# A change to a kernel

A Trainium2 kernel in Tile. Each change is traced through the code before it is run; then its result is given, and at the end why.

## The inputs

From the reference program:

~~~python
D_MODEL = 1024
BATCH = 1
SEQ = 2048
DEPTH = 1
D_MIX = D_MODEL
HEAD_DIM = 64
ATTN_WIDTH = D_MIX // 2
ATTN_HEADS = ATTN_WIDTH // HEAD_DIM
CONV_DIM = D_MIX - ATTN_WIDTH
CONV_GROUPS = 8
CONV_K = 3
D_FF = 2816
BLOCK_Q = 128
EPS = 1e-6
N_MOD = 6
IN_SPLITS = (ATTN_WIDTH, 2 * ATTN_WIDTH, 3 * ATTN_WIDTH, 3 * ATTN_WIDTH + ATTN_HEADS,
             3 * ATTN_WIDTH + ATTN_HEADS + CONV_DIM, 3 * ATTN_WIDTH + ATTN_HEADS + 2 * CONV_DIM)
D_IN = 3 * ATTN_WIDTH + ATTN_HEADS + 3 * CONV_DIM
kernel_name = "hymba_fox_shortconv_convffn_adaln"
_drawn_inputs = setup_inputs
def setup_inputs(seed: int = 0) -> dict:
    key = jax.random.key(seed)
    ks = jax.random.split(key, 16)
    f32 = jnp.float32
    nrm = lambda k, shape, std: jax.random.normal(k, shape, f32) * std
    return {
        "x": nrm(ks[0], (BATCH, SEQ, D_MODEL), 1.0),
        "c": nrm(ks[1], (BATCH, D_MODEL), 1.0),
        "w_ada": nrm(ks[2], (DEPTH, D_MODEL, N_MOD * D_MODEL), 0.5 * D_MODEL ** -0.5),
        "b_ada": nrm(ks[3], (DEPTH, N_MOD * D_MODEL), 0.02),
        "norm1_g": 1.0 + nrm(ks[4], (DEPTH, D_MODEL), 0.02),
        "w_in": nrm(ks[5], (DEPTH, D_MODEL, D_IN), D_MODEL ** -0.5),
        "b_forget": jax.random.uniform(ks[6], (DEPTH, ATTN_HEADS), f32, 1.0, 4.0),
        "q_norm_g": 1.0 + nrm(ks[7], (DEPTH, HEAD_DIM), 0.02),
        "k_norm_g": 1.0 + nrm(ks[8], (DEPTH, HEAD_DIM), 0.02),
        "conv_mix_w": nrm(ks[9], (DEPTH, CONV_K, CONV_DIM), CONV_K ** -0.5),
        "w_out": nrm(ks[10], (DEPTH, D_MIX, D_MODEL), D_MIX ** -0.5),
        "norm2_g": 1.0 + nrm(ks[11], (DEPTH, D_MODEL), 0.02),
        "w_up": nrm(ks[12], (DEPTH, D_MODEL, 2 * D_FF), D_MODEL ** -0.5),
        "ffn_conv_w": nrm(ks[13], (DEPTH, CONV_K, 2 * D_FF), CONV_K ** -0.5),
        "w_down": nrm(ks[14], (DEPTH, D_FF, D_MODEL), D_FF ** -0.5),
    }
def setup_inputs(seed=0):
    import zlib
    import numpy as np
    out = dict(_drawn_inputs(seed))
    spreads = {}
    factors = {'norm1_g': 6.038,
     'q_norm_g': 200.0,
     'k_norm_g': 200.0,
     'norm2_g': 63.172,
     'b_forget': 57.136}
    for name, (base, spread) in spreads.items():
        noise = np.random.default_rng([zlib.crc32(name.encode()), seed]).standard_normal(out[name].shape)
        drawn = base * np.exp(spread * noise) if base else spread * noise
        out[name] = __import__('jax').numpy.asarray(drawn.astype(out[name].dtype))
    for name, factor in factors.items():
        out[name] = (out[name] * factor).astype(out[name].dtype)
    return out
~~~

## The kernel

This version passes the check below. Parts that the changes do not touch are left out, as marked.

~~~python
from contextlib import ExitStack
from itertools import chain
import concourse.bass as bass
import concourse.tile as tile
from concourse import mybir
from concourse.masks import make_identity
from concourse._compat import with_exitstack
F32 = mybir.dt.float32
F32R = mybir.dt.float32r
F16 = mybir.dt.float16
BF16 = mybir.dt.bfloat16
I32 = mybir.dt.int32
AF = mybir.ActivationFunctionType
ALU = mybir.AluOpType
AX = mybir.AxisListType
PSUM = bass.MemoryType.PSUM
DRAM = bass.MemoryType.DRAM
P = 128
S = 2048
D = 1024
H = 8
DH = 64
AW = 512
CD = 512
DFF = 2816
NT = S // P
KD = D // P
NPAIR = DFF // P
NJ = NPAIR // 2
EPS = 1e-6
NEG = -1.0e38
LN_PS = 9.704060527839234
WU = (NT + 1) * P
WB = 9
LEAD = 1
GROUP = 2
MID = 7
HS = 1.0
LINES = 528
NTEMP = 7
# ... lines 41 to 60 left out
):
    nc = tc.nc
    V, A, G, T = nc.vector, nc.scalar, nc.gpsimd, nc.tensor
# ... lines 64 to 66 left out
    const = ctx.enter_context(tc.tile_pool(name="const", bufs=1))
    edge = ctx.enter_context(tc.tile_pool(name="edge", bufs=1, side="right"))
    edge.tile([P, 120], F32, name="edge")
    dram = ctx.enter_context(tc.tile_pool(name="dram", bufs=1, space=DRAM))
    q_hi = dram.tile([P, 4, S], F16, name="q_hi")
    q_lo = dram.tile([P, 4, S], F16, name="q_lo")
    k_hi = dram.tile([P, 4, S], F16, name="k_hi")
    k_lo = dram.tile([P, 4, S], F16, name="k_lo")
    v_sc = dram.tile([S, AW], F32, name="v_sc")
    v16_sc = dram.tile([4, S, 2, P], F16, name="v16_sc")
    nf_sc = dram.tile([H, S], F32, name="nf_sc")
    m_at = [dram.tile([P, S], F32, name=f"m_at{i}") for i in range(4)]
    m_cv = [dram.tile([P, S], F32, name=f"m_cv{i}") for i in range(4)]
    x1_sc = [dram.tile([P, D], F32, name=f"x1_sc{i}") for i in range(NT)]
    y_op = {n: [dram.tile([P, D], F32, name=f"y_{n}_{j}") for j in range(NJ)] for n in ("b11", "b21", "b22", "t1", "t2", "t3", "t4")}
    w_sc = [dram.tile([P, 2 * D], F32, name=f"w_sc{j}") for j in range(NJ)]
    up_sc = [dram.tile([P, 7 * D], F16, name=f"up_sc{i}") for i in range(NPAIR)]
    ident = const.tile([P, P], F32, name="ident")
    make_identity(nc, ident)
    ident_b = const.tile([P, P], BF16, name="ident_b")
    V.tensor_copy(ident_b, ident)
    ones = const.tile([P, P], F32, name="ones")
    V.memset(ones, 1.0)
    maskb = const.tile([P, P], BF16, name="maskb")
    V.memset(maskb, 0.0)
    G.affine_select(out=maskb, in_=maskb, pattern=[[-1, P]], compare_op=ALU.is_ge, fill=NEG, base=0, channel_multiplier=1)
    cst = const.tile([P, P], F32, name="cst")
    g2n = const.tile([P, KD], F32, name="g2n")
    fcw = const.tile([P, 132], F32, name="fcw")
    a1 = const.tile([P, KD], F32, name="a1")
    sh1 = const.tile([P, KD], F32, name="sh1")
    a2 = const.tile([P, KD], F32, name="a2")
    sh2 = const.tile([P, KD], F32, name="sh2")
    cact = const.tile([P, KD], F32, name="cact")
    gq = const.tile([P, 2], F32, name="gq")
    qk = cst[:, 96:102]
    rg = cst[:, 104:112]
    gates = const.tile([P, 2 * D], F32, name="gates")
    halo = const.tile([P, 2 * NPAIR, 2], F32, name="halo")
    G.memset(halo, 0.0)
    bf_b = const.tile([P, H], F32, name="bf_b")
    fg = const.tile([P, H, NT], F32, name="fg")
    vmax = const.tile([P, NT], F32, name="vmax")
    vs = const.tile([P, 1], F32, name="vs")
    vi = const.tile([P, 1], F32, name="vi")
    def rsqrt_steps(pool, v, n, tag):
        b = pool.tile([P, 16], I32, tag=tag + "b", name=tag + "b")[:, 0:n]
        y = pool.tile([P, 16], F32, tag=tag + "y", name=tag + "y")[:, 0:n]
        t = pool.tile([P, 16], F32, tag=tag + "t", name=tag + "t")[:, 0:n]
        yield V.tensor_scalar(b, v.bitcast(I32), 1, None, op0=ALU.logical_shift_right)
        yield V.tensor_scalar(y.bitcast(I32), b, -1.0, 1597463007.0, op0=ALU.mult, op1=ALU.add)
        yield V.tensor_scalar(v, v, -0.5, None, op0=ALU.mult)
        for it in range(3):
            yield V.tensor_tensor(t, y, y, op=ALU.mult)
            yield V.tensor_tensor(t, t, v, op=ALU.mult)
            yield V.scalar_tensor_tensor(v if it == 2 else y, t, 1.5, y, op0=ALU.add, op1=ALU.mult)
    def rsqrt(*args):
        for _ in rsqrt_steps(*args):
            pass
    def pool_copy(dst, src):
        G.tensor_scalar(dst, src, 1.0, 0.0, op0=ALU.mult, op1=ALU.add)
    K = tc.keep_in_program_order
    def mm3(acc, ah, al, bh, bl, first, last, pin=True):
        for a, b, st, sp in ((ah, bh, first, False), (ah, bl, False, False), (al, bh, False, last)):
            ins = T.matmul(acc, lhsT=a, rhs=b, start=st, stop=sp)
            if pin:
                K(ins)
    st = ExitStack()
    end = ctx.enter_context(ExitStack())
    with ExitStack() as ph:
        wpool = ph.enter_context(tc.tile_pool(name="wpool", bufs=8))
        ps_t = ph.enter_context(tc.tile_pool(name="ps_t", bufs=2, space=PSUM))
        ps_m = ph.enter_context(tc.tile_pool(name="ps_m", bufs=6, space=PSUM))
        h_hi = [[None] * 4 for _ in range(KD)]
        h_lo = [[None] * 4 for _ in range(KD)]
        def alloc_h(pool, chunks):
            for k in range(KD):
                for i in chunks:
                    t = pool.tile([P, 1024], F16, name=f"h{k}_{i}")
                    h_hi[k][i], h_lo[k][i] = t[:, 0:512], t[:, 512:1024]
        scales = wpool.tile([P, 8], F32, name="scales", bufs=1)
        rh = scales[:, 0:1]
        def power_of_two(pool, m, s, top):
            n = m.shape[1]
            pt = pool.tile([P, 512], F32, tag="tr", name="pt")
# ... lines 152 to 156 left out
            pt = pool.tile([P, 512], F32, tag="tr", name="pt")
# ... lines 158 to 163 left out
        def unscale(rw, both, inv):
            V.tensor_tensor(both, rw, rh, op=ALU.mult)
            V.reciprocal(inv, both)
        junk_w = wpool.tile([P, LINES], BF16, name="junk_w", bufs=1)
        def weigh(raw, n, at):
            A.activation(junk_w[:, 0:n], raw, AF.Abs, accum_out=at)
        def scaled_split(pair, raw, scale):
            hi, lo = pair
            A.activation(hi, raw, AF.Copy, scale=scale)
            V.scalar_tensor_tensor(lo, raw, scale, hi, op0=ALU.mult, op1=ALU.subtract)
        def weight_group(srcs, shape, tag, at_once=1):
            n = len(srcs)
            g = wpool.tile([P, 16], F32, tag="group", name="group", bufs=3)
# ... lines 177 to 179 left out
            def steps():
                for src in srcs:
                    raws.append(wpool.tile([P, LINES], F32, tag="wr", name="wr")[:, 0:512])
# ... lines 183 to 197 left out
                for n, raw in enumerate(raws, 1):
                    t = wpool.tile([P, 2 * LINES], F16, tag=tag, name=tag)
# ... lines 200 to 207 left out
        def columns_of(col, tag):
            return weight_group([w_in[k * P : (k + 1) * P, col : col + AW] for k in range(KD)], [P, AW], tag)
        def conv_group(j):
            return weight_group(
                [
                    w_in[hf * 512 : (hf + 1) * 512, col + j * P : col + (j + 1) * P].rearrange("(k p) n -> p k n", p=P)
                    for col in (3 * AW + H, 3 * AW + H + 2 * CD, 3 * AW + H + CD) for hf in range(2)
                ],
                [P, 4, P], ("wh", "wl")[j % 2], 2 if j else 1,
            )
        with ExitStack() as pa:
            ap = pa.enter_context(tc.tile_pool(name="ap", bufs=1, side="right"))
            wap = tc.tile_pool(name="wap", bufs=4)
            wap_pool = wap.__enter__()
            sm = ap.tile([P, P], F32, name="sm")
            sm2 = ap.tile([P, P], F32, name="sm2")
            sm3 = ap.tile([P, P], F32, name="sm3")
# ... lines 225 to 231 left out
            hap = tc.tile_pool(name="ha", bufs=1, side="right")
            ha = hap.__enter__()
            hf0 = [ha.tile([P, 512], F32, name=f"hf{k}") for k in range(KD)]
            h0 = [[ha.tile([P, 512], F32R, name=f"h{e}{k}") for e in "hl"] for k in range(KD)]
            wsum = ap.tile([P, KD], F32, name="wsum")
            wv16 = []
            def load_x(ch):
                for i in range(4 * ch, 4 * ch + 4):
                    x_t.append(ap.tile([P, D], F32, tag="x", name="x_t", bufs=8))
                    nc.sync.dma_start(x_t[i], x[i * P : (i + 1) * P, :])
            load_x(0)
            pt = ps_t.tile([P, 512], F32, tag="tr", name="pt")
# ... lines 244 to 246 left out
            ce = ap.tile([P, KD], F32, name="ce")
# ... lines 248 to 251 left out
            bg = ap.tile([P, KD], F32, name="bg")
            V.scalar_tensor_tensor(bg, cst[:, KD : 2 * KD], 1.0, cst[:, 48:56], op0=ALU.add, op1=ALU.mult)
            wv, rv = [], []
            def modulation(j, other=()):
                other = iter(other)
                pmod = ps_t.tile([P, 512], F32, tag="tr", name="pmod")
                wa = wap_pool.tile([P, KD, 2 * P], F32, tag="wa", name="wa")
# ... lines 259 to 263 left out
                raw = wpool.tile([P, LINES], F32, tag="wr", name="wvr")[:, 0 : AW + H]
                rv.append(raw)
                nc.sync.dma_start(raw, w_in[j * P : (j + 1) * P, 2 * AW : 3 * AW + H])
                acc = [wap_pool.tile([P, 2 * P], F32, tag=f"mo{e}", name="acc", bufs=2) for e in range(2)]
# ... lines 268 to 289 left out
                hi, lo = [wpool.tile([P, LINES], F32R, tag=t, name=t)[:, 0 : AW + H] for t in ("wh", "wl")]
# ... lines 291 to 294 left out
            def normalize(ch):
                ss = ap.tile([P, 16], F32, tag="ss", name="ss", bufs=2)[:, 0:4]
                for t in range(4):
                    i = ch * 4 + t
                    junk = ap.tile([P, D], BF16, tag="junk", name="junk")
# ... lines 300 to 308 left out
            def transpose_in(ch, k):
                pt = ps_t.tile([P, 512], F32, tag="tr", name="pt")
                for t in range(4):
                    K(T.transpose(pt[:, t * P : (t + 1) * P], x_t[ch * 4 + t][:, k * P : (k + 1) * P], ident))
                hf32 = ap.tile([P, 512], F32, tag="hf", name="hf32", bufs=2) if ch else hf0[k]
                K(A.activation(hf32, pt, AF.Identity, bias=sh1[:, k : k + 1], scale=a1[:, k : k + 1]))
                if ch:
                    pool_copy(h_hi[k][ch], hf32)
                    K(V.tensor_tensor(h_lo[k][ch], hf32, h_hi[k][ch], op=ALU.subtract))
                    return
                K(A.activation(h0[k][0], hf32, AF.Copy))
                return lambda: K(V.tensor_tensor(h0[k][1], hf32, h0[k][0].bitcast(F32), op=ALU.subtract))
            def value_products(pv, ch, t, k):
                ah, al = [h[:, t * P : (t + 1) * P] for h in ((h_hi[k][ch], h_lo[k][ch]) if ch else h0[k])]
                for n in range(2):
                    bh, bl = [w[:, n * 260 : (n + 1) * 260] for w in (wv16 if ch else wv)[k]]
                    mm3(pv[n][:, 0:260], ah, al, bh, bl, k == 0, k == KD - 1)
# ... lines 326 to 328 left out
            def first_scales():
                t, u = [ap.tile([P, KD], F32, tag=n, name="abs") for n in ("abs_a", "abs_s")]
# ... lines 331 to 345 left out
                for k in range(KD):
                    t = ap.tile([P, 2 * LINES], F16, tag="wv", name="wv16", bufs=8)
# ... lines 348 to 354 left out
            def pin(norms):
                for ins in norms:
                    K(ins)
            early = [[ps_m.tile([P, 512], F32, tag="mm", name="pv") for _ in range(2)] for _ in range(3)]
# ... lines 359 to 381 left out
            alloc_h(ph.enter_context(tc.tile_pool(name="hb", bufs=1)), (0, 1))
# ... lines 383 to 393 left out
            for ch in range(4):
# ... lines 395 to 398 left out
                for t in range(4):
# ... lines 400 to 404 left out
                    else:
                        pv = [ps_m.tile([P, 512], F32, tag="mm", name="pv") for _ in range(2)]
# ... lines 407 to 417 left out
                    vt = ap.tile([P, AW], F32, tag="vt", name="vt", bufs=2)
# ... lines 419 to 427 left out
                    if i == 5:
                        hap.__exit__(None, None, None)
                        alloc_h(ph.enter_context(tc.tile_pool(name="hc", bufs=1)), (2, 3))
# ... lines 431 to 436 left out
            pt = ps_t.tile([P, 512], F32, tag="tr", name="pt")
# ... lines 438 to 445 left out
        bp = ph.enter_context(tc.tile_pool(name="bp", bufs=2))
        loads = tc.tile_pool(name="lp", bufs=1, side="right")
# ... lines 448 to 450 left out
        e_ = bp.tile(n, F32, tag="e_", name="e_", bufs=1)
        s_ = bp.tile(n, F32, tag="s_", name="s_", bufs=1)
        p_ = bp.tile(n, F32, tag="p_", name="p_", bufs=1)
        V.tensor_scalar(e_, f2, -1.0, None, op0=ALU.mult)
        V.tensor_tensor(e_, e_, f2, op=ALU.max)
        A.activation(e_, e_, AF.Exp, scale=-1.0)
        V.tensor_scalar(s_, e_, 2.0, None, op0=ALU.add)
        V.reciprocal(s_, s_)
        V.tensor_tensor(s_, s_, e_, op=ALU.mult)
        V.tensor_tensor(e_, s_, s_, op=ALU.mult)
# ... lines 461 to 463 left out
        V.scalar_tensor_tensor(p_, p_, 1.0, s_, op0=ALU.add, op1=ALU.mult)
        V.tensor_scalar(e_, f2, 0.0, None, op0=ALU.min)
        V.scalar_tensor_tensor(f2, p_, -2.0, e_, op0=ALU.mult, op1=ALU.add)
        tri = bp.tile(n, F32, tag="p_", name="tri", bufs=1)
        G.affine_select(out=tri, in_=ones, pattern=[[1, P]], compare_op=ALU.is_ge, fill=0.0, base=0, channel_multiplier=-1)
        blk = bp.tile([P, H, NT], F32, tag="s_", name="blk", bufs=1)
# ... lines 470 to 480 left out
        cum = bp.tile(n, F32, tag="e_", name="cum", bufs=1)
        def running_sum():
            pc = ps_t.tile([P, 512], F32, tag="tr", name="pc")
            K(T.matmul(pc[:, 0:P], lhsT=f2, rhs=tri, start=True, stop=True))
            V.tensor_copy(cum, pc[:, 0:P])
        def running_offset():
            po = ps_t.tile([P, 512], F32, tag="tr", name="po")
            K(T.matmul(po[:, 0:1], lhsT=blk.rearrange("p h t -> p (h t)"), rhs=cum[:, P - 1 : P], start=True, stop=True))
            off = bp.tile([P, 1], F32, name="off", bufs=1)
            V.tensor_copy(off, po[:, 0:1])
            V.tensor_scalar(cum, cum, off, -1.0, op0=ALU.add, op1=ALU.mult)
            V.tensor_scalar(cum, cum, qk[:, 3:4], None, op0=ALU.mult)
            nc.scalar.dma_start(nf_sc.rearrange("h (t k) -> (h t) k", k=P), cum)
        gm = bp.tile([2, 2], F32, name="gm", bufs=1)
        def largest_gains():
            pt = ps_t.tile([P, 512], F32, tag="tr", name="pt")
            K(T.transpose(pt[0:2, 0:P], gq, ident))
            V.tensor_reduce(gm[:, 0:1], pt[0:2, 0:P], axis=AX.X, op=ALU.max, apply_absolute_value=True)
            V.tensor_scalar(gm, ident[0:2, 0:2], gm[:, 0:1], 8.0, op0=ALU.mult, op1=ALU.mult)
        def gain_scales():
            pt = ps_t.tile([P, 512], F32, tag="tr", name="pt")
# ... lines 502 to 512 left out
        vr = bp.tile([1, 1], F32, name="vr", bufs=1)
        def largest_value():
            vm = bp.tile([P, 1], F32, name="vm", bufs=1)
            V.tensor_reduce(vm, vmax, axis=AX.X, op=ALU.max)
            pt = ps_t.tile([P, 512], F32, tag="tr", name="pt")
            K(T.transpose(pt[0:1, 0:P], vm, ident))
            V.tensor_reduce(vr, pt[0:1, 0:P], axis=AX.X, op=ALU.max)
        def value_scale():
            pt = ps_t.tile([P, 512], F32, tag="tr", name="pt")
            K(T.matmul(pt[:, 0:1], lhsT=ones[0:1, :], rhs=vr, start=True, stop=True))
            V.tensor_scalar(vs, pt[:, 0:1], 1.0e-30, None, op0=ALU.max)
            V.tensor_scalar(vs.bitcast(I32), vs.bitcast(I32), 0x7F800000, None, op0=ALU.bitwise_and)
            V.reciprocal(vs, vs)
            V.tensor_scalar(vs.bitcast(I32), vs.bitcast(I32), 0x7F800000, None, op0=ALU.bitwise_and)
            V.tensor_scalar(vs, vs, 16384.0, None, op0=ALU.mult)
            V.reciprocal(vi, vs)
        def value_tile(i):
            vt = bp.tile([P, AW], F32, tag="tf", name="vt")
            nc.sync.dma_start(vt, v_sc[i * P : (i + 1) * P, :])
            def split():
                vo = bp.tile([P, H, P], F16, tag="th", name="vo")
                v3 = vt.rearrange("p (h d) -> p h d", d=DH)
                A.activation(vo[:, :, 0:DH], v3, AF.Copy, scale=vs)
                V.scalar_tensor_tensor(vo[:, :, DH:P], v3, vs, vo[:, :, 0:DH], op0=ALU.mult, op1=ALU.subtract)
                nc.sync.dma_start(
                    v16_sc[:, i * P : (i + 1) * P, :, :].rearrange("r p a d -> p r a d"),
                    vo.rearrange("p (r a) d -> p r a d", a=2),
                )
            return split
        splits = []
        def value_tiles(i):
            if splits:
                splits.pop()()
            if i < NT:
                splits.append(value_tile(i))
        def project(w, units, col, gain, dst_hi, dst_lo, hooks, lull, group):
            def finish(i, qn):
                pt = ps_t.tile([P, 512], F32, tag="tr", name="pt")
# ... lines 551 to 554 left out
                tf = bp.tile([P, 512], F32, tag="tf", name="tf")
                th = bp.tile([P, 512], F16, tag="th", name="th")
                tl = bp.tile([P, 512], F16, tag="tl", name="tl")
# ... lines 558 to 563 left out
            for i in range(NT):
                ch, t = divmod(i, 4)
                acc = ps_m.tile([P, 512], F32, tag="mm", name="acc")
# ... lines 567 to 575 left out
                sq = bp.tile([P, 512], F32, tag="z", name="sq")
                A.activation(sq, acc, AF.Square)
                r = bp.tile([P, 16], F32, tag="r", name="r")[:, 0:H]
# ... lines 579 to 581 left out
                qn = bp.tile([P, H, DH], F32, tag="qn", name="qn", bufs=4)
# ... lines 583 to 590 left out
            def finish_last():
                finish(*normed.pop(0))
                if col == 0 and not normed:
                    value_tiles(NT)
            return finish_last
        def load_ada(m):
            col, q = (3, 4, 2, 5)[m // 4] * D, m % 4
            wms = [lp.tile([P, 256], F32, tag="wm", name="wm", bufs=16) for _ in range(KD)]
            for k, wm in enumerate(wms):
                nc.sync.dma_start(wm, w_ada[k * P : (k + 1) * P, col + q * 256 : col + (q + 1) * 256])
            return col, q, wms
        def modulate(col, q, wms):
            acc = bp.tile([P, 256], F32, tag="mo", name="mo", bufs=2)
# ... lines 604 to 608 left out
            def columns():
                pm = ps_t.tile([P, 512], F32, tag="tr", name="pm")
# ... lines 611 to 622 left out
            def rows():
                o = (0 if col == 2 * D else D) + q * 256
                pm = ps_t.tile([P, 512], F32, tag="tr", name="pm")
                K(T.matmul(pm[:, 0:256], lhsT=ones, rhs=acc, start=True, stop=True))
                V.tensor_tensor(gates[:, o : o + 256], pm[:, 0:256], gates[:, o : o + 256], op=ALU.add)
            return columns if col in (3 * D, 4 * D) else rows
        pieces, ahead = [], []
        def piece():
            if pieces:
                pieces.pop(0)()
            if ahead:
                pieces.append(modulate(*ahead.pop(0)))
            if taken[1] < 16:
                ahead.append(load_ada(taken[1]))
                taken[1] += 1
        taken = [0, 0]
        l1 = bp.tile([P, 88], F32, name="l1", bufs=1)
        up_tiles, seen = [], [0]
        def magnitudes():
            while len(up_tiles) == 3 or seen[0] == 88 and up_tiles:
                n, t = up_tiles.pop(0)
                K(A.activation(t, t, AF.Abs, accum_out=l1[:, n : n + 1]))
            if seen[0] < 88:
                n = seen[0]
                t = lp.tile([P, 512], F32, tag="wx", name="wx", bufs=4)
                k, i = divmod(n, 11)
                K(nc.sync.dma_start(t, w_up[k * P : (k + 1) * P, i * 512 : (i + 1) * 512]))
                up_tiles.append((n, t))
                seen[0] += 1
        def down_sums():
            todo = []
            def load(j):
                ab = [lp.tile([P, D], F32, tag="wd", name="wd", bufs=4) for _ in range(2)]
                for e, w in enumerate(ab):
                    K(nc.sync.dma_start(w, w_down[(2 * j + e) * P : (2 * j + e + 1) * P, :]))
                todo.append(ab)
            def keep(j, n, src0, src1, op):
                t = lp.tile([P, 512], F32, tag="ws", name="ws", bufs=6)
                K(V.tensor_tensor(t, src0, src1, op=op))
                kept.append(lambda: K(nc.sync.dma_start(w_sc[j][:, n * 512 : (n + 1) * 512], t)))
                return t
# ... lines 664 to 684 left out
        def up_scales():
            m = bp.tile([P, 2], F32, name="m", bufs=1)
            t, u = [bp.tile([P, KD], F32, tag=n, name="abs", bufs=1) for n in ("p_", "s_")]
# ... lines 688 to 694 left out
            pt = ps_t.tile([P, 512], F32, tag="tr", name="pt")
# ... lines 696 to 699 left out
            pt = ps_t.tile([P, 512], F32, tag="tr", name="pt")
# ... lines 701 to 717 left out
        def load_head(h):
# ... lines 719 to 722 left out
            for tag, srcs in (("kh", (k_hi,)), ("qs", (q_hi, q_lo)), ("kl", (k_lo,))):
                t = sp.tile([P, S], F16, tag=tag, name=tag)
# ... lines 725 to 727 left out
            t = sp.tile([P, S], F32, tag="nf", name="nf")
# ... lines 729 to 732 left out
        for j in range(4):
# ... lines 734 to 738 left out
            for ch in range(4):
                if j == 3 and ch == 2:
                    loads.__exit__(None, None, None)
                    sp = st.enter_context(tc.tile_pool(name="sp", bufs=2, side="right"))
# ... lines 743 to 746 left out
                for name in ("x", "c", "b"):
                    pr[name] = ps_m.tile([P, 512], F32, tag="mm", name="pr")
# ... lines 749 to 758 left out
                z = bp.tile([P, LINES], F32, tag="z", name="z")[:, 0:514]
# ... lines 760 to 772 left out
                bt = bp.tile([P, 512], F32, tag="qn", name="bt", bufs=4)
                A.activation(bt, pr["b"], AF.Copy, scale=inv)
                y = bp.tile([P, 512], F32, tag="tf", name="y")
# ... lines 776 to 782 left out
    fb = end.enter_context(tc.tile_pool(name="fb", bufs=1))
    rim = fb.tile([P, 32], F32, name="rim")
    sums, om, osc, oinv = rim[:, 0:16], rim[:, 16:18], rim[:, 18:20], rim[:, 20:21]
    def raw_tile():
        return fq.tile([P, 1024], F32, tag="raw", name="raw", bufs=4)
    def pair_tiles():
        return (
            fq.tile([P, 1024], F32R, tag="hi", name="hi", bufs=4),
            fq.tile([P, 1024], F32R, tag="lo", name="lo", bufs=4),
        )
    def halves(tiles):
        return [[t[:, n * 512 : (n + 1) * 512] for t in tiles] for n in range(2)]
    order = (4, 5, 6, 7, 0, 1, 2, 3)
    wo, kept, src, wp, mp = {}, {}, {}, {}, {}
    def load_out(n):
        hf, k = n // 8, order[n % 8]
        n0 = hf * 512
        wo[k, hf] = t = fb.tile([P, 512], F32, tag=f"wo{k}{hf}", name="wo")
        K(nc.sync.dma_start(t, w_out[k * P : (k + 1) * P, n0 : n0 + 512]))
        if n == 0:
            wo["junk"] = fb.tile([P, 1024], BF16, tag="src7", name="junk")
        return (
            lambda: K(G.tensor_tensor(t, t, gates[:, n0 : n0 + 512], op=ALU.mult)),
            lambda: K(A.activation(wo["junk"][:, 0:512], t, AF.Abs, accum_out=sums[:, n : n + 1])),
        )
    def out_scales(pool):
        K(V.tensor_reduce(om[:, 0:1], vmax, axis=AX.X, op=ALU.max))
        K(V.scalar_tensor_tensor(om[:, 0:1], vi, 32768.0, om[:, 0:1], op0=ALU.mult, op1=ALU.max))
        K(V.tensor_reduce(om[:, 1:2], sums, axis=AX.X, op=ALU.max))
        yield
        gm = rim[0:2, 22:24]
        pt = pool.tile([P, 512], F32, tag="x", name="pt")
        K(T.transpose(pt[0:2, 0:P], om, ident))
        K(V.tensor_reduce(gm[:, 0:1], pt[0:2, 0:P], axis=AX.X, op=ALU.max))
        K(V.tensor_scalar(gm, ident[0:2, 0:2], gm[:, 0:1], None, op0=ALU.mult))
        yield
        pt = pool.tile([P, 512], F32, tag="x", name="pt")
        K(T.matmul(pt[:, 0:2], lhsT=ones[0:2, :], rhs=gm, start=True, stop=True))
        bits = osc.bitcast(I32)
        K(V.tensor_scalar(osc, pt[:, 0:2], 2.0**-40, 2.0**60, op0=ALU.max, op1=ALU.min))
        K(V.tensor_scalar(bits, bits, 0x7F800000, None, op0=ALU.bitwise_and))
        K(V.reciprocal(osc, osc))
        K(V.tensor_scalar(bits, bits, 0x7F800000, None, op0=ALU.bitwise_and))
        K(V.tensor_scalar(osc, osc, 16384.0, None, op0=ALU.mult))
        K(V.tensor_tensor(oinv, osc[:, 0:1], osc[:, 1:2], op=ALU.mult))
        K(V.reciprocal(oinv, oinv))
        yield
    def load_mixed(Q, i):
        k, cols = order[i], slice(Q * 512, (Q + 1) * 512)
        src[Q, k] = fb.tile([P, 512], F32, tag=f"src{i}", name="src")
        K(nc.sync.dma_start(src[Q, k], m_at[k][:, cols] if k < 4 else m_cv[k - 4][:, cols]))
    def scaled_pair(tile, raw, scale):
        hi, lo = tile[:, 0:512], tile[:, 512:1024]
        K(A.activation(hi, raw, AF.Copy, scale=scale))
        K(V.scalar_tensor_tensor(lo, raw, scale, hi, op0=ALU.mult, op1=ALU.subtract))
        return hi, lo
    def prepare(Q, hf, i):
        k = order[i]
        if Q == 0:
            if i % 2 == 0:
                wp["two"] = fq.tile([P, 2048], F16, tag=("hi", "lo")[hf], name="wp", bufs=4)
            n0 = i % 2 * 1024
            wp[k, hf] = scaled_pair(wp["two"][:, n0 : n0 + 1024], wo[k, hf], osc[:, 1:2])
        if hf == 0:
            mp[Q, k] = scaled_pair(fb.tile([P, 1024], F16, tag=f"wo{k}{Q % 2}", name="mp"), src[Q, k], osc[:, 0:1])
            if Q < 3:
                load_mixed(Q + 1, i)
    def mixed():
        todo = [(Q, hf, i) for Q in range(4) for hf in range(2) for i in range(8)]
        prepare(*todo[0])
        ready = 1
        yield
        for n, (Q, hf, i) in enumerate(todo):
            n0, k = hf * 512, order[i]
            rows = [slice((Q * 4 + t) * P, (Q * 4 + t + 1) * P) for t in range(4)]
            while ready < min(n + (3 if n < 14 else 5), 64):
                prepare(*todo[ready])
                ready += 1
            if hf == 0 and i == 2:
                if Q < 3:
                    kept[Q] = [wide_temp()[:, 0:D] if Q == 1 else raw_tile() for _ in range(4)]
                    for xp, r in zip(kept[Q], rows):
                        K(nc.sync.dma_start(xp, x[r, :]))
            if Q == 3 and i == 2:
                kept[3] = [fb.tile([P, 512], F32, tag=f"src{4 * hf + t}", name="x_q") for t in range(4)]
                for xp, r in zip(kept[3], rows):
                    K(nc.sync.dma_start(xp, x[r, n0 : n0 + 512]))
            if i == 0:
                acc = [ps_d.tile([P, 512], F32, tag="d", name="acc") for _ in range(4)]
            if i != 6:
                for t in range(4):
                    for e in (i,) if i < 7 else (6, 7):
                        a, b = [m[:, t * P : (t + 1) * P] for m in mp[Q, order[e]]]
                        mm3(acc[t], a, b, *wp[order[e], hf], e == 0, e == 7)
            if i == 7:
                for t in range(4):
                    xp = kept[Q][t][:, n0 : n0 + 512] if Q < 3 else kept[Q][t]
                    K(V.scalar_tensor_tensor(xp, acc[t], oinv, xp, op0=ALU.mult, op1=ALU.add))
                    if Q == 3:
                        G.dma_start(x1_sc[Q * 4 + t][:, n0 : n0 + 512], xp)
                    elif hf:
                        G.dma_start(x1_sc[Q * 4 + t], kept[Q][t])
            yield
    with ExitStack() as ph:
        cs = ph.enter_context(tc.tile_pool(name="cs", bufs=6))
        cp = ph.enter_context(tc.tile_pool(name="cp", bufs=2))
        ps_s = st.enter_context(tc.tile_pool(name="ps_s", bufs=4, space=PSUM, side="right"))
        ps_x = ph.enter_context(tc.tile_pool(name="ps_x", bufs=3, space=PSUM))
        ps_o = ph.enter_context(tc.tile_pool(name="ps_o", bufs=1, space=PSUM))
        def load_values(pr):
            v16 = cp.tile([P, NT, 2, P], F16, tag="v16", name="v16")
            nc.sync.dma_start(v16, v16_sc[pr].rearrange("(t p) a d -> p t a d", p=P))
            return v16
        v16 = [load_values(0)]
        ring = ps_o.tile([P, 512], F32, name="po").rearrange("p (a b d) -> p a b d", b=2, d=DH)
# ... lines 898 to 910 left out
        def product(g):
            if len(products) > g:
                return
            while len(products) < min(g + GROUP, len(chunks)):
# ... lines 915 to 917 left out
                ps = ps_s.tile([P, 512], F32, tag="s", name="ps")
# ... lines 919 to 924 left out
        def scores(un):
            nf = heads[un["h"]][3]
            un["s"] = s_t = cs.tile([P, WU], F32, tag="s", name="s_t", bufs=3)
            mx = cs.tile([P, 4, 4], F32, tag="mx", name="mx")[:, 0:2, :]
            un["l"] = cs.tile([P, 2], F32, tag="l", name="l", bufs=12)
# ... lines 930 to 948 left out
        def weights(un):
            s_t = un["s"]
            nb = cs.tile([P, 2], F32, tag="nb", name="nb")
            K(A.activation(nb, un["mx"], AF.Copy, scale=qk[:, 5:6], bias=LN_PS))
            for p, (_, n, b0) in enumerate(un["parts"]):
                cols = s_t[:, b0 * P : (b0 + n) * P]
                K(A.activation(cols, cols, AF.Exp, bias=nb[:, p : p + 1], scale=qk[:, 4:5], accum_out=un["l"][:, p : p + 1]))
                yield
            un["wide"] = wide = cp.tile([P, 2, WU - WB * P], F16, tag="wide", name="wide", bufs=3)
        def turn(un):
            s_t = un["s"]
            near = cp.tile([P, 2, WB, P], F16, tag="near", name="near", bufs=3)
            far = cp.tile([P, 2, NT + 1 - WB, P], F16, tag="far", name="far", bufs=3)
# ... lines 962 to 967 left out
            def blocks(b0):
                nb = min(4, WB - b0)
                pt = ps_x.tile([P, 512], F32, tag="x", name="pt")
                for b in range(nb):
                    K(T.transpose(pt[:, b * P : (b + 1) * P], s_t[:, (b0 + b) * P : (b0 + b + 1) * P], ident))
                th, tl = [near[:, a, b0 : b0 + nb, :].rearrange("p b n -> p (b n)") for a in range(2)]
                K(A.activation(th, pt[:, 0 : nb * P], AF.Copy))
                late.append((tl, pt[:, 0 : nb * P], th))
            def rest():
                tl, pt, th = late.pop(0)
                K(V.tensor_tensor(tl, pt, th, op=ALU.subtract))
# ... lines 979 to 1013 left out
        def divide(un):
            h, u, po2 = un["h"], un["u"], rings[0]
            o = un["at"][:, NT - 1 - u : u - 1 if u else None : 2 * u + 1 - NT, (h % 2) * DH : (h % 2 + 1) * DH]
            K(V.tensor_tensor(o, po2, un["l"].unsqueeze(2).broadcast_to([P, 2, DH]), op=ALU.mult))
        def divide_early(un):
            for _ in range(4):
                yield
            if un["u"] >= 6:
                divide(un)
        def store(at, pr, chs):
            for ch in chs:
                pt = ps_x.tile([P, 512], F32, tag="x", name="pt")
                for t in range(4):
                    K(T.transpose(pt[:, t * P : (t + 1) * P], at[:, ch * 4 + t, :], ident))
                if pr < 3:
                    tm = fb.tile([P, 512], F32, tag=f"src{ch}", name="tm")
                else:
                    tm = cp.tile([P, 1024], F32, tag="wide", name="tm", bufs=3)[:, 0:512]
                K(A.activation(tm, pt, AF.Copy, scale=vi))
                nc.sync.dma_start(m_at[pr][:, ch * 512 : (ch + 1) * 512], tm)
                yield
        units = []
        slow = []
        gated = []
        nu = NT // 2
        for s in range(H * nu + 8):
            h, u = divmod(s, nu)
            run = []
            if h < H:
                if u == 0:
# ... lines 1044 to 1046 left out
                    if h % 2 == 0:
                        if h:
                            v16.append(load_values(h // 2))
                        at = cp.tile([P, NT, P], F32, tag="at", name="at")
                elif h + 1 < H:
                    steps[u - 1]()
                units.append({"h": h, "u": u, "at": at})
            for back, stage in ((1, weights), (0, scores), (4, divide_early), (2, turn), (4, values)):
                if 0 <= s - back < H * nu:
                    run.append(stage(units[s - back]))
            if s >= 16 and s % 16 in (0, 4):
                slow.append(store(units[s - 5]["at"], (s - 16) // 16, (0, 3) if s % 16 == 0 else (1, 2)))
            if s % 2 == 0 and 28 <= s < 60:
                gated.append(load_out((s - 28) // 2))
            if (H - 1) * nu <= s < H * nu - 1:
                load_mixed(0, s - (H - 1) * nu)
            if s == 61:
                slow.append(out_scales(ps_x))
            if s == H * nu:
                st.close()
                fq = end.enter_context(tc.tile_pool(name="fq", bufs=2, side="right"))
                ps_d = end.enter_context(tc.tile_pool(name="ps_d", bufs=4, space=PSUM, side="right"))
            if s == H * nu:
                mix = mixed()
                next(mix)
            n = 0
            while run or n < 3:
                run = [g for g in run if next(g, 1) is None]
                n += 1
                if n == 3:
                    slow = [g for g in slow if next(g, 1) is None]
            if 28 <= s < 60 and s % 2:
                gated[-1][0]()
            if 30 <= s <= 60 and s % 2 == 0:
                gated[(s - 30) // 2][1]()
            if s == H * nu:
                load_mixed(0, 7)
            if s >= H * nu:
                next(mix)
        for g in slow:
            for _ in g:
                pass
    with ExitStack() as ph:
        fp = ph.enter_context(tc.tile_pool(name="fp", bufs=1))
        ps_u = ph.enter_context(tc.tile_pool(name="ps_u", bufs=3, space=PSUM))
        ps_n = ph.enter_context(tc.tile_pool(name="ps_n", bufs=1, space=PSUM))
        def temp():
            return fp.tile([P, 512], F32, tag="t2", name="t2", bufs=NTEMP)
        def wide_temp():
            return fp.tile([P, 1040], F32, tag="w4", name="w4", bufs=5)[:, 0:1026]
        bt = {}
        def high(raw, hi):
            K(A.activation(hi, raw, AF.Copy))
        def low(raw, hi, lo):
            K(V.tensor_tensor(lo, raw, hi, op=ALU.subtract))
        def pair(name, k):
            both = fp.tile([P, 1024], F16, tag=f"{name}{k}", name=name)
            bt[name, k] = both[:, 0:512], both[:, 512:1024]
            return bt[name, k]
        diff = lambda o, a, b: K(V.tensor_tensor(o, a, b, op=ALU.subtract))
        xn = {}
        def columns(Q, k):
            pt = ps_n.tile([P, 512], F32, tag="n", name="pt")
            for t in range(4):
                K(T.transpose(pt[:, t * P : (t + 1) * P], xn[Q][t][:, k * P : (k + 1) * P], ident))
            h = temp()
            K(A.activation(h, pt, AF.Identity, bias=sh2[:, k : k + 1], scale=a2[:, k : k + 1]))
            return h
        def norm2(Q):
            if Q == 0:
                fp.tile([P, 96], F32, name="rim2")
            ss = fp.tile([P, 16], F32, tag="ss", name="ss", bufs=2)[:, 0:4]
            xn[Q] = kept[Q]
            for t in range(4):
                junk = fp.tile([P, D], BF16, tag="t2", name="junk", bufs=NTEMP)
# ... lines 1122 to 1168 left out
        def turn(Q, k):
            pt = ps_n.tile([P, 512], F32, tag="n", name="pt")
            for t in range(4):
                K(T.transpose(pt[:, t * P : (t + 1) * P], xn[Q][t][:, k * P : (k + 1) * P], ident))
            def affine():
                h = temp()
                K(A.activation(h, pt, AF.Identity, bias=sh2[:, k : k + 1], scale=a2[:, k : k + 1]))
                return h
            return affine
        def norm2_late(Q):
            ss = fp.tile([P, 16], F32, tag="ss", name="ss", bufs=2)[:, 0:4]
# ... lines 1180 to 1184 left out
            for t in range(4):
                junk = fp.tile([P, D], BF16, tag="t2", name="junk", bufs=NTEMP)
# ... lines 1187 to 1197 left out
            if Q % 2 == 0:
# ... lines 1199 to 1211 left out
                return
            def sums(k, b1, b2):
                b22, t1s, t2s, t3s, t4s = [pair(name, k) for name in ("b22", "t1", "t2", "t3", "t4")]
                b11, b21 = bt["b11", k], bt["b21", k]
# ... lines 1216 to 1241 left out
            def go_on():
                for g in list(running):
                    if next(g, 1):
                        running.remove(g)
# ... lines 1246 to 1265 left out
        def up_pair():
            n, j = divmod(used[0], 4)
            used[0] += 1
            return [fb.tile([P, 1024], F16, tag=f"wo{order[2 * j + e]}{n % 2}", name="pair") for e in range(2)]
        def up_weights(i):
            raws = [raw_tile() if i else fp.tile([P, 1024], F32, tag="first", name="raw", bufs=2) for _ in range(2)]
# ... lines 1272 to 1302 left out
        def kept_columns(pairs):
            at = 0
            for both in pairs:
                for t in both:
                    n = 512 if both is pairs[3] else D
                    yield t[:, 0:n], slice(at, at + n)
                    at += n
        def keep_weights(i):
            for t, c in kept_columns(made.pop(i)):
                K(nc.sync.dma_start(up_sc[i][:, c], t))
        def kept_weights(i):
            pairs = [up_pair() for _ in range(4)]
            for t, c in kept_columns(pairs):
                K(nc.sync.dma_start(t, up_sc[i][:, c]))
            yield [*halves(pairs[0]), *halves(pairs[1]), *halves(pairs[2]), halves(pairs[3])[0]]
            while True:
                yield
        ready = {}
        def kept_first():
            wts = kept_weights(0)
            ready["ops"] = next(wts)
            ready["wts"] = wts
            yield
        def first_weights():
            wts = up_weights(0)
            ready["ops"] = next(wts)
            ready["wts"] = wts
            for _ in range(5):
                next(wts)
                yield
        def split_pair(raw):
            hi, lo = pair_tiles()
            K(A.activation(hi, raw, AF.Copy))
            K(V.tensor_tensor(lo, raw, hi.bitcast(F32), op=ALU.subtract))
            y, wd = halves((hi, lo))
            return (*y, *wd)
        plan = (("a11", "b11"), ("a12", "b21"), ("s2", "t2"), ("s3", "t3"), ("a22", "t4"), ("s1", "t1"), ("s4", "b22"))
        def load_operands(hv, p, j):
            w, y = plan[p]
            raw = raw_tile()
            K(nc.sync.dma_start(raw[:, 0:512], y_op[y][j][:, hv * 512 : (hv + 1) * 512]))
            n = int(w[1:])
            if w[0] == "s":
                part = w_sc[j][:, (n - 1) * 512 : n * 512]
            else:
                r, c = divmod(n - 11, 10)
                part = w_down[(2 * j + c) * P : (2 * j + c + 1) * P, r * 512 : (r + 1) * 512]
            K(nc.sync.dma_start(raw[:, 512:1024], part))
            return raw
        raws, pairs = {}, {}
        def first_pairs(hv):
            for i in range(3):
                raws[0, i] = load_operands(hv, 0, i)
            yield
            for i in range(3):
                pairs[0, i] = split_pair(raws.pop((0, i)))
                yield
            while True:
                yield
        stores, sums = [], {}
        def store_later(dst, src):
            stores.append(lambda: K(nc.sync.dma_start(dst, src)))
        def flush():
            while stores:
                stores.pop(0)()
        def down_inputs(i, hv, y):
# ... lines 1369 to 1371 left out
            if i % 2 == 0:
                t12 = fq.tile([P, 1024], F32, tag="lo", name="t12", bufs=4)
# ... lines 1374 to 1379 left out
            t34 = fq.tile([P, 1024], F32, tag="lo", name="t34", bufs=4)
# ... lines 1381 to 1388 left out
        def up(hv):
            def product(acc, pair, name, first):
                ah, al = pair
                for k in range(4):
                    c = slice(k * P, (k + 1) * P)
                    bh, bl = bt[name, k]
                    for a, b, st, sp in (
                        (ah[:, c], bh, first and k == 0, False), (ah[:, c], bl, False, False), (al[:, c], bh, False, k == 3)
                    ):
                        K(T.matmul(acc, lhsT=a, rhs=b, start=st, stop=sp, skip_group_check=True))
            def keep_halo(u, ct):
                if hv == 0:
                    K(A.activation(halo[:, ct, :], u[:, 1024:1026], AF.Copy))
            def tap(u, ct):
                y = wide_temp()[:, 0:1024]
                K(A.activation(y, u[:, 0:1024], AF.Copy, scale=fcw[:, ct : ct + 1]))
                return y
            def taps(y, u, ct):
                for m in (1, 2):
                    K(V.scalar_tensor_tensor(y, u[:, m : m + 1024], fcw[:, m * 44 + ct : m * 44 + ct + 1], y, op0=ALU.mult, op1=ALU.add))
            def finish(i, p1, Y, gate, val, yg):
# ... lines 1410 to 1417 left out
                y = fq.tile([P, 1024], F32, tag="hi", name="y", bufs=4)
# ... lines 1419 to 1423 left out
            for i in range(NPAIR):
                o11, o12, os2, os4, os3, o22, os1 = ops
                flush()
                X, Y, Z = [
                    (ps_u.tile([P, 512], F32, tag="u", name="acc") if i % 2 else ps_d.tile([P, 512], F32, tag="d", name="acc"))
# ... lines 1429 to 1475 left out
        def down(hv, side):
# ... lines 1477 to 1479 left out
            u2, u3 = [[fb.tile([P, 512], F32, tag=f"src{4 * n + t}", name="u") for t in range(4)] for n in range(2)]
            gate = [gates[:, D + n * 512 : D + (n + 1) * 512] for n in range(2)]
            xs = {}
            def x1_tiles(c, n):
                xs[c, n] = [fb.tile([P, 512], F32, tag=f"wo{4 * c + t}1", name="xs") for t in range(4)]
                for xp, r in zip(xs[c, n], rows[c]):
                    K(nc.sync.dma_start(xp, x1_sc[r.start // P][:, n * 512 : (n + 1) * 512]))
            def banks(kinds):
                return [
                    ps_d.tile([P, 512], F32, tag="d", name="acc") if k == "d" else ps_u.tile([P, 512], F32, tag="u", name="acc")
                    for k in kinds
                ]
            def rest():
                return fp.tile([P, 1024], F32, tag="first", name="g", bufs=2)[:, 0:512]
            def finish_block(c, n, t, total):
                g = rest()
                K(V.tensor_tensor(g, total, gate[n], op=ALU.mult))
                add(xs[c, n][t], xs[c, n][t], g)
                K(nc.sync.dma_start(out[rows[c][t], n * 512 : (n + 1) * 512], xs[c, n][t]))
# ... lines 1499 to 1548 left out
        early = chain(steps[0], (None for _ in range(1)), steps[1], weights)
# ... lines 1550 to 1556 left out
_INS = ["x", "c", "w_ada", "b_ada", "norm1_g", "w_in", "b_forget", "q_norm_g", "k_norm_g", "conv_mix_w", "w_out",
        "norm2_g", "w_up", "ffn_conv_w", "w_down"]
_OUTS = [((1, 2048, 1024), "float32")]
def kernel(**inputs):
# ... lines 1561 to 1567 left out
    for name in _INS:
        a = _np.ascontiguousarray(inputs[name])
        arrays[f"in_{name}_dram"] = a
        args.append(nc.dram_tensor(f"in_{name}_dram", a.shape, _mybir.dt.from_np(a.dtype), kind="ExternalInput").ap())
    for i, (shape, dtype) in enumerate(_OUTS):
        dt = _mybir.dt.from_np(_np.dtype(dtype))
        args.append(nc.dram_tensor(f"out_{i}_dram", shape, dt, kind="ExternalOutput").ap())
# ... lines 1575 to 1579 left out
~~~

## The check

Each version is built for the chip and then run in the instruction-level simulator with its race detector on. The run must end, and the outputs must be finite and agree with the reference within bounds. A version can fail by a data race, a semaphore race, a deadlock, NaN or inf, wrong values, a read of memory that it has not written, or a refusal by the build. The simulator fills memory that was never written with NaN and refuses most reads of bytes that still belong to an earlier tile. Tile gives a tile its slot at its first write; tiles of one tag take their slots in the order in which the code first writes them, while other ready work may be reordered; a deadlock over slots is found when the kernel is built. The race detector takes semaphore waits and drains, with what follows from them, as order. Queue order serves between TensorE's matmuls and transposes, except in the row-tile case below; on another engine it does not order a compute instruction's write after an earlier compute instruction's read, whatever the distance. It also counts as data races, when nothing orders them, two engines on one PSUM bank and 32-partition quadrant, reads included; two matmuls from different row tiles of one tiling mode into one bank and quadrant; and two Pool instructions in which different Q7 cores both read or both write the same 16 partitions, the cores being counted from each operand's start partition. A wait on an engine's compute instruction covers its earlier compute instructions. Most reads of SBUF or PSUM bytes last written under another tensor's name are refused, padding included.

## Change 1, to the kernel above

~~~diff
--- before.py
+++ after.py
@@ -793,7 +793,7 @@
     def halves(tiles):
         return [[t[:, n * 512 : (n + 1) * 512] for t in tiles] for n in range(2)]
     order = (4, 5, 6, 7, 0, 1, 2, 3)
-    wo, kept, src, wp, mp = {}, {}, {}, {}, {}
+    wo, kept, src, wps, mp = {}, {}, {}, {}, {}
     def load_out(n):
         hf, k = n // 8, order[n % 8]
         n0 = hf * 512
@@ -813,17 +813,20 @@
         gm = rim[0:2, 22:24]
         pt = pool.tile([P, 512], F32, tag="x", name="pt")
         K(T.transpose(pt[0:2, 0:P], om, ident))
-        K(V.tensor_reduce(gm[:, 0:1], pt[0:2, 0:P], axis=AX.X, op=ALU.max))
-        K(V.tensor_scalar(gm, ident[0:2, 0:2], gm[:, 0:1], None, op0=ALU.mult))
+        top = rim[0:2, 24:25]
+        K(V.tensor_reduce(top, pt[0:2, 0:P], axis=AX.X, op=ALU.max))
+        K(V.tensor_tensor(gm, ident[0:2, 0:2], top.broadcast_to([2, 2]), op=ALU.mult))
         yield
         pt = pool.tile([P, 512], F32, tag="x", name="pt")
         K(T.matmul(pt[:, 0:2], lhsT=ones[0:2, :], rhs=gm, start=True, stop=True))
-        bits = osc.bitcast(I32)
-        K(V.tensor_scalar(osc, pt[:, 0:2], 2.0**-40, 2.0**60, op0=ALU.max, op1=ALU.min))
-        K(V.tensor_scalar(bits, bits, 0x7F800000, None, op0=ALU.bitwise_and))
-        K(V.reciprocal(osc, osc))
-        K(V.tensor_scalar(bits, bits, 0x7F800000, None, op0=ALU.bitwise_and))
-        K(V.tensor_scalar(osc, osc, 16384.0, None, op0=ALU.mult))
+        s0, s1 = pt[:, 0:2], pt[:, 2:4]
+        b0, b1 = s0.bitcast(I32), s1.bitcast(I32)
+        K(V.tensor_scalar(s1, s0, 2.0**-40, 2.0**60, op0=ALU.max, op1=ALU.min))
+        K(V.tensor_scalar(b0, b1, 0x7F800000, None, op0=ALU.bitwise_and))
+        K(V.reciprocal(s1, s0))
+        K(V.tensor_scalar(b0, b1, 0x7F800000, None, op0=ALU.bitwise_and))
+        K(V.tensor_scalar(osc, s0, 16384.0, None, op0=ALU.mult))
+        yield
         K(V.tensor_tensor(oinv, osc[:, 0:1], osc[:, 1:2], op=ALU.mult))
         K(V.reciprocal(oinv, oinv))
         yield
@@ -839,24 +842,28 @@
     def prepare(Q, hf, i):
         k = order[i]
         if Q == 0:
-            if i % 2 == 0:
-                wp["two"] = fq.tile([P, 2048], F16, tag=("hi", "lo")[hf], name="wp", bufs=4)
+            if (hf, i // 2) not in wps:
+                wps[hf, i // 2] = fq.tile([P, 2048], F16, tag=("hi", "lo")[hf], name="wp", bufs=4)
             n0 = i % 2 * 1024
-            wp[k, hf] = scaled_pair(wp["two"][:, n0 : n0 + 1024], wo[k, hf], osc[:, 1:2])
+            wps["k", k, hf] = scaled_pair(wps[hf, i // 2][:, n0 : n0 + 1024], wo[k, hf], osc[:, 1:2])
         if hf == 0:
             mp[Q, k] = scaled_pair(fb.tile([P, 1024], F16, tag=f"wo{k}{Q % 2}", name="mp"), src[Q, k], osc[:, 0:1])
             if Q < 3:
                 load_mixed(Q + 1, i)
-    def mixed():
+    def mixed(pool):
         todo = [(Q, hf, i) for Q in range(4) for hf in range(2) for i in range(8)]
-        prepare(*todo[0])
-        ready = 1
+        early = pool.tile([P, 4096], F16, tag="at", name="early")
+        k = order[0]
+        wps["k", k, 0] = scaled_pair(early[:, 0:1024], wo[k, 0], osc[:, 1:2])
+        mp[0, k] = scaled_pair(early[:, 1024:2048], src[0, k], osc[:, 0:1])
+        later = [*todo[1:6], todo[0], *todo[6:]]
+        ready = 0
         yield
         for n, (Q, hf, i) in enumerate(todo):
             n0, k = hf * 512, order[i]
             rows = [slice((Q * 4 + t) * P, (Q * 4 + t + 1) * P) for t in range(4)]
-            while ready < min(n + (3 if n < 14 else 5), 64):
-                prepare(*todo[ready])
+            while ready < min(n + (2 if n < 6 else 3 if n < 14 else 5), 64):
+                prepare(*later[ready])
                 ready += 1
             if hf == 0 and i == 2:
                 if Q < 3:
@@ -873,7 +880,7 @@
                 for t in range(4):
                     for e in (i,) if i < 7 else (6, 7):
                         a, b = [m[:, t * P : (t + 1) * P] for m in mp[Q, order[e]]]
-                        mm3(acc[t], a, b, *wp[order[e], hf], e == 0, e == 7)
+                        mm3(acc[t], a, b, *wps["k", order[e], hf], e == 0, e == 7)
             if i == 7:
                 for t in range(4):
                     xp = kept[Q][t][:, n0 : n0 + 512] if Q < 3 else kept[Q][t]
@@ -1056,32 +1063,31 @@
                     run.append(stage(units[s - back]))
             if s >= 16 and s % 16 in (0, 4):
                 slow.append(store(units[s - 5]["at"], (s - 16) // 16, (0, 3) if s % 16 == 0 else (1, 2)))
-            if s % 2 == 0 and 28 <= s < 60:
-                gated.append(load_out((s - 28) // 2))
+            if s % 2 == 0 and 14 <= s < 46:
+                gated.append(load_out((s - 14) // 2))
             if (H - 1) * nu <= s < H * nu - 1:
                 load_mixed(0, s - (H - 1) * nu)
-            if s == 61:
+            if s == 49:
                 slow.append(out_scales(ps_x))
+            if s == H * nu - 1:
+                mix = mixed(cp)
             if s == H * nu:
                 st.close()
                 fq = end.enter_context(tc.tile_pool(name="fq", bufs=2, side="right"))
                 ps_d = end.enter_context(tc.tile_pool(name="ps_d", bufs=4, space=PSUM, side="right"))
-            if s == H * nu:
-                mix = mixed()
-                next(mix)
             n = 0
             while run or n < 3:
                 run = [g for g in run if next(g, 1) is None]
                 n += 1
                 if n == 3:
                     slow = [g for g in slow if next(g, 1) is None]
-            if 28 <= s < 60 and s % 2:
+            if 14 <= s < 46 and s % 2:
                 gated[-1][0]()
-            if 30 <= s <= 60 and s % 2 == 0:
-                gated[(s - 30) // 2][1]()
+            if 16 <= s <= 46 and s % 2 == 0:
+                gated[(s - 16) // 2][1]()
             if s == H * nu:
                 load_mixed(0, 7)
-            if s >= H * nu:
+            if s >= H * nu - 1:
                 next(mix)
         for g in slow:
             for _ in g:
~~~

### Trace

**Step 1. Hunks in order.**
- The dictionary `wp` becomes `wps`.
- `out_scales`: the maximum goes to `top = rim[0:2, 24:25]`, and `gm` is one `tensor_tensor` with a broadcast operand. The power-of-two chain runs in PSUM columns 0:2 and 2:4 of `pt`. One `yield` is added.
- `prepare`: weight tiles are keyed `(hf, i // 2)` and operands `("k", k, hf)`.
- `mixed(pool)`: the first operand pairs go to `early`, `[P, 4096]` F16, tag `at` of `cp`. The order becomes `later`, with new lookahead bounds.
- `mm3` reads `wps["k", ...]`.
- Schedule: `load_out` moves from s=28..58 to s=14..44, `out_scales` from 61 to 49, and the first `next(mix)` from 64 to the end of 63.

**Step 2. Is `gm` right and legal?** `pt[0:2, 0:P]` reduces to `top`, one value per partition. `ident[0:2, 0:2]` times the broadcast gives diag(max0, max1), all four elements written. Both SBUF inputs start at partition 0, so the quadrant hazard in the Trainium skill's VectorE page does not arise. `rim` has 32 columns; `sums`, `om`, `osc`, `oinv` and `gm` occupy 0:21 and 22:24, so column 24 overlaps none of the printed views. The matmul with `ones[0:2, :]` puts both maxima on every partition, as before.

**Step 3. The PSUM chain.** `s1 = clamp(s0)`, `b0 = b1 & mask`, `s1 = 1/s0`, `b0 = b1 & mask`, `osc = s0 * 16384`. That is the old sequence alternating between two column pairs. Is it legal for VectorE to write PSUM? The skill's PSUM page limits such writes to 4-byte dtypes and tensor inputs from PSUM to one. F32 and I32 qualify, and each line has one tensor input. Columns 2:4 are written by the clamp before `b1` reads them. No matmul accumulates there later, so the written-bits play no part. `pt` owns its bank, and Tile orders the dependent VectorE lines.

**Step 4. Are `sums` complete at s=49?** `load_out` n is issued at s=14+2n, so n=15 at s=44. `gated[-1][0]()` runs at s=15+2n, last at 45, always on the entry just appended. `gated[(s - 16) // 2][1]()` gives index 0 at s=16 and 15 at s=46. All sixteen columns of `sums` are therefore issued before s=49. The generator advances at s=49, 50, 51 and 52: `osc` is set at 51 and `oinv` at 52. The first reader of `osc` outside `out_scales` comes at the end of s=63. `vmax`, `vi` and `gates` belong to the earlier phase in the printed lines.

**Step 5. Does the earlier load disturb `fb` tags?** `junk` takes `src7` at s=14 and is last written at s=46. The next `src7` tile is `load_mixed(0, 7)` at s=64. The `tm` stores use `src0`..`src3` at s=16 through 53, before `load_mixed(0, 0)` at s=56. Each `wo{k}{hf}` tag has only its own tile until `mp` replaces it. Nothing collides.

**Step 6. `ps_x` slots.** Tag `x` has three. A store begun at s=48 writes at 48 and 49; the next writes at 52 and 53. `out_scales` writes its two `pt` tiles at 50 and 51, between them, at the same `n == 3` point that stores use. The lines of `turn` that drain `late` are partly left out. The printed consumers of each new `pt` follow its write directly in program order, so no new wait on a later instruction appears.

**Step 7. Slot of `early`.** `at` is `[P, 16, 128]` F32, 8192 bytes; `early` is 4096 × 2 = 8192 bytes, so no growth. Tiles of tag `at` come at h=0, 2, 4, 6, with two slots. `early` is the fifth and takes the h=4 slot. Its last readers are the transposes of the stores begun at s=48 (`units[43]`) and s=52 (`units[47]`), finished by s=53. The h=6 tile, still needed by the stores at s=64 and 68, lies in the other slot. First write at s=63 is safe. Only columns 0:2048 are written, and only those are read.

**Step 8. Inputs of the early pairs.** `wo[4, 0]` was loaded at s=14 and gated at s=15. `src[0, 4]` was loaded at s=56 from `m_cv[0]`. Neither write needs `fq`, which opens only at s=64.

**Step 9. Run the lookahead.** `later` is todo 1, 2, 3, 4, 5, 0, 6, 7, 8...
- n=0 (s=64): ready to 2, items 1 and 2; matmuls use the `early` pair.
- n=1: item 3. n=2: item 4. n=3: item 5. Each n uses an item already prepared.
- n=4: item 0 replaces `wps["k", 4, 0]` and `mp[0, 4]`; the matmuls use item 4.
- n=5: item 6, uses item 5. n=6: items 7 and 8, no matmul.
- n=7 (s=71): item 9; matmuls use 6 and 7.
- n=8: item 10; `mp[0, 4]` is the permanent tile and item 8 is present.
- n=14: ready to 19. n=63: the bound is 64, all prepared.

**Step 10. Does `early` outlive `cp`?** The loop ends at s=71, then `ph` closes. The dictionary entries left `early` at n=4, so Q=1..3 and hf=1 read permanent tiles. Its only matmuls are those of n=0.

**Step 11. Could item 0 find its sources overwritten?** `wo40` is next used by `mp[0, 4]`, written in the same `prepare` after `wo[4, 0]` is read. `src0` is reloaded by `load_mixed(1, 0)` only after `src[0, 4]` is read. No printed call reloads either earlier; the first later consumer of `src[1, 4]` is item 16, reached at n=12.

**Step 12. Half-filled weight tiles.** Item 1 creates `wps[0, 0]` and writes columns 1024:2048. Item 0 writes 0:1024 at n=4, and that half is first read at Q=1. Four pairs per `hf` meet `bufs=4` on `hi` and on `lo`, so no fifth allocation waits on a live tile. Two-element and three-element keys cannot coincide.

**Step 13. Forecast.** No printed access is left unordered, unwritten or illegal. The riskiest new access is the write of `early` into a recycled `at` slot; `store(units[s - 5]["at"], ...)`, done with that slot by s=53, and the replacement of the pair at n=4 close it. The remaining doubt lies in the hidden parts of `turn` and `values`, and in any unseen use of the name `wp`. The version is expected to pass.

Verdict before the run: it passes the check (chance of passing: 84 in 100).

### Result

The version passed the check. It also gave the right result on a Trainium2 chip.

## Why change 1 passed

A near version was refused by the build:

~~~text
ValueError: Not enough space for pool "fp" with 99 kb per partition, max_allocated=0 in MemoryType.SB. There was 97.5 kb per partition left
  Pool allocated at kernel.py:1094
  line 1580, in kernel: kernel_body(tc, *args)
~~~

From that version to this one (the hunks that bear on the fault; 3 others are left out):

~~~diff
--- before.py
+++ after.py
@@ -842,25 +843,26 @@
         k = order[i]
         if Q == 0:
-            if i % 2 == 0 and (i or hf):
-                wp["two"] = fq.tile([P, 2048], F16, tag=("hi", "lo")[hf], name="wp", bufs=4)
-            elif (i, hf) == (1, 0):
-                wp["two"] = fq.tile([P, 2048], F16, tag="hi", name="wp", bufs=4)
+            if (hf, i // 2) not in wps:
+                wps[hf, i // 2] = fq.tile([P, 2048], F16, tag=("hi", "lo")[hf], name="wp", bufs=4)
             n0 = i % 2 * 1024
-            first = fb.tile([P, 1024], F16, name="wp") if i == hf == 0 else wp["two"][:, n0 : n0 + 1024]
-            wp[k, hf] = scaled_pair(first, wo[k, hf], osc[:, 1:2])
+            wps["k", k, hf] = scaled_pair(wps[hf, i // 2][:, n0 : n0 + 1024], wo[k, hf], osc[:, 1:2])
         if hf == 0:
             mp[Q, k] = scaled_pair(fb.tile([P, 1024], F16, tag=f"wo{k}{Q % 2}", name="mp"), src[Q, k], osc[:, 0:1])
             if Q < 3:
                 load_mixed(Q + 1, i)
-    def mixed():
+    def mixed(pool):
         todo = [(Q, hf, i) for Q in range(4) for hf in range(2) for i in range(8)]
-        prepare(*todo[0])
-        ready = 1
+        early = pool.tile([P, 4096], F16, tag="at", name="early")
+        k = order[0]
+        wps["k", k, 0] = scaled_pair(early[:, 0:1024], wo[k, 0], osc[:, 1:2])
+        mp[0, k] = scaled_pair(early[:, 1024:2048], src[0, k], osc[:, 0:1])
+        later = [*todo[1:6], todo[0], *todo[6:]]
+        ready = 0
         yield
         for n, (Q, hf, i) in enumerate(todo):
             n0, k = hf * 512, order[i]
             rows = [slice((Q * 4 + t) * P, (Q * 4 + t + 1) * P) for t in range(4)]
-            while ready < min(n + (3 if n < 14 else 5), 64):
-                prepare(*todo[ready])
+            while ready < min(n + (2 if n < 6 else 3 if n < 14 else 5), 64):
+                prepare(*later[ready])
                 ready += 1
             if hf == 0 and i == 2:
@@ -1069,5 +1071,5 @@
                 slow.append(out_scales(ps_x))
             if s == H * nu - 1:
-                mix = mixed()
+                mix = mixed(cp)
             if s == H * nu:
                 st.close()
~~~

The likeliest break is on-chip space. The near version's message decides it: pool `fp` wants 99 kb per partition and 97.5 kb is left, 1.5 kb short. The message names only `fp`, not the tile at fault.

Of the lines that differ, `first = fb.tile([P, 1024], F16, name="wp") if i == hf == 0` adds a tile to `fb`, which stays open while `fp` is allocated. It takes 1024 × 2 = 2048 bytes, or 2 kb. Removing it leaves 99.5 kb, 0.5 kb more than `fp` needs.

The passing version puts that first pair in `early = pool.tile([P, 4096], F16, tag="at", name="early")`, reached by `mix = mixed(cp)`. An `at` tile is 16 × 128 × 4 = 8192 bytes and `early` is 4096 × 2 = 8192, so the tag does not grow. `cp` also closes before `fp` opens.

Borrowing that slot creates a lifetime limit. `later = [*todo[1:6], todo[0], *todo[6:]]` prepares item 0 again at n=4, in a `wps[0, 0]` half and in tag `wo40`. Of the matmuls only those of n=0 read `early`, and later passes read permanent tiles. The slot's former owner, the h=4 tile, was last read at s=53, and `early` is first written at s=63.

The trace in hindsight. The forecast was right. Step 7 decided it with the equal 8192-byte sizes ("so no growth") and the two-slot rotation. Steps 9 and 10 closed the lifetime.

Step 11 is false in "item 16, reached at n=12". The bound is n + 3 = 15 at n=12 and 16 at n=13, which prepares only up to `later[15]`. At n=14 it becomes 19, so item 16 is first prepared there. The conclusion stands.

Steps 6 and 13 leaned on left-out parts of `turn` and `values`. The pass settles those slot doubts and any unseen use of `wp` for this build and simulator run. The separate chip run gave the right result.

To carry over. When a temporary moves between pools in a kernel near its space limit, count its bytes in every pool alive at the tightest later allocation. If it borrows a slot in a pool that closes sooner, check that every later use has been given a permanent copy.
